# A change to a kernel

A Trainium2 kernel in Tile. Each change is traced through the code before it is run; then its result is given, and at the end why.

## The inputs

From the reference program:

~~~python
D_MODEL = 1024
BATCH = 1
SEQ = 256
DEPTH = 2
GRID_W = 64
CTX_LEN = 256
N_FOURIER_GROUPS = 4
FOURIER_GROUP = 128
FOURIER_WIDTH = N_FOURIER_GROUPS * FOURIER_GROUP
N_Q_HEADS = 8
N_KV_HEADS = 2
HEAD_DIM = 64
GROUP = N_Q_HEADS // N_KV_HEADS
ATTN_WIDTH = N_Q_HEADS * HEAD_DIM
KV_WIDTH = N_KV_HEADS * HEAD_DIM
WINDOW = 128
BLOCK = 128
ROPE_BASE = 10000.0
OFF_Q = FOURIER_WIDTH
OFF_K = OFF_Q + ATTN_WIDTH
OFF_V = OFF_K + KV_WIDTH
OFF_G = OFF_V + KV_WIDTH
IN_WIDTH = OFF_G + 2 * D_MODEL
D_FF_DENSE = 2816
N_EXPERTS = 8
TOP_K = 2
D_FF_EXPERT = 3584
N_DENSE = (DEPTH + 1) // 2
N_MOE = DEPTH // 2
N_MOD = 6
EPS = 1e-6
NEG = -1e30
kernel_name = "hybrid_fourier_swa_moe_dit"
_drawn_inputs = setup_inputs
def setup_inputs(seed: int = 0) -> dict:
    key = jax.random.key(seed)
    ks = jax.random.split(key, 21)
    f32 = jnp.float32
    nrm = lambda k, shp, s: jax.random.normal(k, shp, f32) * s
    D = D_MODEL
    return {
        "x": nrm(ks[0], (BATCH, SEQ, D), 1.0),
        "c": nrm(ks[1], (BATCH, D), 1.0),
        "ctx": nrm(ks[2], (BATCH, CTX_LEN, D), 1.0),
        "c_ctx": nrm(ks[3], (D,), 1.0),
        "w_mod": nrm(ks[4], (DEPTH, D, N_MOD * D), 0.5 * D ** -0.5),
        "b_mod": nrm(ks[5], (DEPTH, N_MOD * D), 0.02),
        "norm1_g": 1.0 + nrm(ks[6], (DEPTH, D), 0.02),
        "norm2_g": 1.0 + nrm(ks[7], (DEPTH, D), 0.02),
        "w_in": nrm(ks[8], (DEPTH, D, IN_WIDTH), D ** -0.5),
        "sink": nrm(ks[9], (DEPTH, N_Q_HEADS), 0.5),
        "w_fourier": nrm(ks[10], (DEPTH, FOURIER_WIDTH, D), FOURIER_WIDTH ** -0.5),
        "w_attn": nrm(ks[11], (DEPTH, ATTN_WIDTH, D), ATTN_WIDTH ** -0.5),
        "w_out": nrm(ks[12], (DEPTH, D, D), D ** -0.5),
        "w_gate_d": nrm(ks[13], (N_DENSE, D, D_FF_DENSE), D ** -0.5),
        "w_up_d": nrm(ks[14], (N_DENSE, D, D_FF_DENSE), D ** -0.5),
        "w_down_d": nrm(ks[15], (N_DENSE, D_FF_DENSE, D), D_FF_DENSE ** -0.5),
        "w_router": nrm(ks[16], (N_MOE, D, N_EXPERTS), D ** -0.5),
        "w_gate_e": nrm(ks[17], (N_MOE, N_EXPERTS, D, D_FF_EXPERT), D ** -0.5),
        "w_up_e": nrm(ks[18], (N_MOE, N_EXPERTS, D, D_FF_EXPERT), D ** -0.5),
        "w_down_e": nrm(ks[19], (N_MOE, N_EXPERTS, D_FF_EXPERT, D), D_FF_EXPERT ** -0.5),
        "final_g": 1.0 + nrm(ks[20], (D,), 0.02),
    }
def setup_inputs(seed=0):
    import zlib
    import numpy as np
    out = dict(_drawn_inputs(seed))
    spreads = {}
    factors = {'ctx': 2.942, 'norm1_g': 5.73, 'norm2_g': 4.626, 'sink': 8.0, 'final_g': 2.944}
    for name, (base, spread) in spreads.items():
        noise = np.random.default_rng([zlib.crc32(name.encode()), seed]).standard_normal(out[name].shape)
        drawn = base * np.exp(spread * noise) if base else spread * noise
        out[name] = __import__('jax').numpy.asarray(drawn.astype(out[name].dtype))
    for name, factor in factors.items():
        out[name] = (out[name] * factor).astype(out[name].dtype)
    return out
~~~

## The kernel

This version passes the check below. Parts that the changes do not touch are left out, as marked.

~~~python
import itertools
from contextlib import ExitStack
import numpy as np
import concourse.bass as bass
import concourse.tile as tile
from concourse import mybir
from concourse._compat import with_exitstack
from concourse.masks import make_identity
F32 = mybir.dt.float32
F32R = mybir.dt.float32r
I32 = mybir.dt.int32
AF = mybir.ActivationFunctionType
OP = mybir.AluOpType
AX = mybir.AxisListType
PSUM = bass.MemoryType.PSUM
D = 1024
KC = D // 128
# ... lines 18 to 58 left out
N_HLB = 5
NT_ = 3
NTAB = 2 * 256 + 256 + 1024
def ap_of(t, off, pat):
    return bass.AP(tensor=t.tensor, offset=t.offset + off, ap=pat)
@with_exitstack
def hybrid_kernel(ctx, tc, x, c, ctx_in, c_ctx, w_mod, b_mod, norm1_g, norm2_g, w_in, sink, w_fourier,
                  w_attn, w_out, w_gate_d, w_up_d, w_down_d, w_router, w_gate_e, w_up_e, w_down_e,
                  final_g, tabs, out, dbg=None):
    nc = tc.nc
    V, A, P_, G, S = nc.vector, nc.scalar, nc.tensor, nc.gpsimd, nc.sync
    dbg = dbg or {}
    def dump(name, ap):
        if name in dbg:
            S.dma_start(dbg[name], ap)
    const = ctx.enter_context(tc.tile_pool(name="const", bufs=1))
    rawp = ctx.enter_context(tc.tile_pool(name="raw", bufs=2))
# ... lines 76 to 82 left out
    def step(q):
        while bgq[q]:
# ... lines 85 to 87 left out
            except StopIteration:
                bgq[q].pop(0)
# ... lines 90 to 101 left out
    def need(l, unit):
        while done.get((l, unit)) is None and step("mod"):
            pass
    class Stream:
        def __init__(self, units, hlp, look, raw_ahead):
# ... lines 107 to 116 left out
            for _ in range(raw_ahead):
                self.load()
        def load(self):
            if self.loaded == len(self.units):
                return
            n, parts = self.units[self.loaded]
            pool, tag = next(self.slots)
            t = pool.tile([128, 8, 256], F32, name="raw", tag=tag)
            k0 = 0
            for ap, nk in parts:
                S.dma_start(t[:, k0:k0 + nk, :], ap)
                k0 += nk
            self.raw[self.loaded] = t
            self.loaded += 1
        def split(self):
# ... lines 132 to 138 left out
            lo = self.hlp.tile([128, 8, 128], F32R, name="wl", tag="wl")
            A.activation(h[:, :n, :], src, AF.Copy)
            self.limb[i] = (h, lo)
            self.split_n += 1
            self.owed = lambda: V.tensor_tensor(lo[:, :n, :], src, h[:, :n, :].bitcast(F32), op=OP.subtract)
        def low(self):
            if self.owed is None:
# ... lines 146 to 149 left out
            if k == 1:
                del self.raw[ui]
                self.load()
# ... lines 153 to 156 left out
        def take(self):
            while self.split_n <= self.next:
                self.split()
            if self.split_n == self.next + 1:
                self.low()
            r = self.limb.pop(self.next)
            self.next += 1
            return r
    def wcols(w, off_rows, n, c0, width):
        return ap_of(w, off_rows * width + c0, [[width, 128], [128 * width, n], [1, 256]])
    def mm3(stream, ps, wh, wl, ks, acts, start=True, stop=True):
# ... lines 168 to 174 left out
        stream.ahead()
    cvec = const.tile([128, KC, 2], F32, name="cvec")
    cld = const.tile([128, 2, KC], F32, name="cld")
    S.dma_start(cld[:, 0, :], ap_of(c, 0, [[KC, 128], [1, KC]]))
    S.dma_start(cld[:, 1, :], ap_of(c_ctx, 0, [[KC, 128], [1, KC]]))
# ... lines 180 to 182 left out
    G.memset(ones, 1.0)
    one_col = const.tile([128, 15], F32, name="one_col")
    G.memset(one_col, 0.0)
    G.memset(one_col[:, 7:8], 1.0)
    mhalf = const.tile([128, 4], F32, name="mhalf")
    G.memset(mhalf, -0.5)
    A.activation(cvec.rearrange("p k v -> p v k"), cld, AF.Silu)
    xT = const.tile([128, KC, T2], F32, name="xT")
    mod = [const.tile([128, 48, 2], F32, name=f"mod{l}") for l in range(2)]
    cols = const.tile([128, 128], F32, name="cols")
    A1 = const.tile([128, KC, 2], F32, name="A1")
    A2 = const.tile([128, KC, 2], F32, name="A2")
    ga = const.tile([128, KC, 2], F32, name="ga")
    sink_b = const.tile([128, 16], F32, name="sink_b")
# ... lines 197 to 203 left out
    def adaln_units(ps_pool, todo, raw_at, nraw, acc_at, nacc, queue, rows=None, may=None):
        total, first, nv0 = sum(t[2] for t in todo), todo[0], todo[0][2]
        gathered = [0, None]
        def finish(l, u, nv, acc):
            if rows:
                while may and not may():
                    yield
                if gathered[1] is None:
# ... lines 212 to 218 left out
                if gathered[0] == total:
                    rw = rows()
                    A.activation(rw[:total, :], ps[:total, :], AF.Copy)
                    yield
                    nu = len(todo)
                    pt = ps_pool.tile([128, 4, nu, nv], F32, name="psm", tag="t", bufs=NT_)
                    for ct in range(4):
                        P_.transpose(pt[:, ct].rearrange("p u v -> p (u v)"),
                                     rw[:total, ct * 128:(ct + 1) * 128], ident[:total, :total])
# ... lines 228 to 236 left out
            ps = ps_pool.tile([128, 4, 2], F32, name="psm", tag="t", bufs=NT_)
# ... lines 238 to 246 left out
        def load(i):
            l, u, nv = todo[i // 8]
            r = raw_at(i)
            queue.dma_start(r, ap_of(w_mod, l * D * NMOD * D + (i % 8) * NMOD * D + u * 512,
                                 [[KC * NMOD * D, 128], [1, 512]]))
            return r
        late = []
        raws = [load(i) for i in range(nraw)]
        yield
        for i in range(8 * len(todo)):
# ... lines 257 to 259 left out
            r = raws.pop(0)
            for v in range(nv):
                s = cvec[:, kc, v:v + 1]
                if kc == 0:
                    V.tensor_scalar(acc[v], r, s, None, op0=OP.mult)
                else:
                    V.scalar_tensor_tensor(acc[v], r, s, acc[v], op0=OP.mult, op1=OP.add)
                yield
            if i + nraw < 8 * len(todo):
                raws.append(load(i + nraw))
# ... lines 270 to 277 left out
            if late and kc == 1:
                yield from finish(*late.pop(0))
        yield
        while late:
            yield from finish(*late.pop(0))
    def scale_cols(dst, l, chunk, gcol, nv):
        V.scalar_tensor_tensor(dst[:, :, :nv], mod[l][:, chunk * 8:chunk * 8 + 8, :nv], 1.0,
                               gcol[:, :, None].to_broadcast([128, 8, nv]), op0=OP.add, op1=OP.mult)
    def gate_cols(l, chunk, factor, nv):
        V.tensor_scalar(ga[:, :, :nv], mod[l][:, chunk * 8:chunk * 8 + 8, :nv], factor, None, op0=OP.mult)
    def make_rstd(src, t0, nt):
        sl = slice(t0, t0 + nt)
        V.tensor_scalar(v4[:, sl], src, 1.0 / D, EPS, op0=OP.mult, op1=OP.add)
        G.tensor_tensor(rstd[:, sl], v4[:, sl], mhalf[:, sl], op=OP.pow)
    def sum_squares(ch, ssum, q, lo, hi):
        if ch == 0:
            A.activation(ssum[:, lo:hi], xT[:, ch, lo:hi], AF.Square)
            return
        A.activation(q, xT[:, ch, lo:hi], AF.Square)
        V.tensor_tensor(ssum[:, lo:hi], ssum[:, lo:hi], q, op=OP.add)
    def stats(ssum, v, ps_pool):
        ps = ps_pool.tile([128, 2], F32, name="pst", tag="t", bufs=NT_)
# ... lines 300 to 303 left out
    class Norm:
        def __init__(self, scale, shift, ring, dg, ps_pool, limbs=None, keep=None, tb=NT_):
            self.scale, self.shift, self.ring, self.dg = scale, shift, ring, dg
            self.limbs, self.keep, self.t, self.n = limbs, keep, {}, 0
            self.psb = ps_pool.tile([128, 512], F32, name="psb", tag="t", bufs=tb)
        def begin(self, v):
            dg = self.dg[:, 2 * v:2 * v + 2, :]
            V.tensor_tensor(dg, ident[:, None, :].to_broadcast([128, 2, 128]),
                            rstd[:, 2 * v:2 * v + 2, None].to_broadcast([128, 2, 128]), op=OP.mult)
            P_.matmul(self.psb[:, v * 256:(v + 1) * 256], ones, dg.rearrange("p t i -> p (t i)"),
# ... lines 314 to 316 left out
        def a(self, ch, v):
            if ch >= KC:
# ... lines 319 to 323 left out
            if self.keep is not None:
                V.scalar_tensor_tensor(t, xT[:, ch, sl], self.scale[:, ch, v:v + 1], self.psb[:, sl],
                                       op0=OP.mult, op1=OP.mult)
                return
            V.tensor_tensor(t, xT[:, ch, sl], self.psb[:, sl], op=OP.mult)
            G.tensor_scalar(t2, t, self.scale[:, ch, v:v + 1], self.shift[:, ch, v:v + 1],
                            op0=OP.mult, op1=OP.add)
        def chunk(self, ch, v):
            self.a(ch + 2, v)
            sl = slice(v * 256, (v + 1) * 256)
            t, t2 = self.t.pop((ch, v))
            if self.keep is not None:
                A.activation(self.keep[:, ch, :], t, AF.Identity, bias=self.shift[:, ch, v:v + 1])
                return
            hh, hl = self.limbs
# ... lines 339 to 341 left out
    def two(n, nk, acts):
        w = [stream.take(), stream.take()]
        ps = [psA.tile([128, 512], F32, name="psp", tag="mm", bufs=3) for _ in range(2)]
        for k in range(nk):
# ... lines 346 to 351 left out
            if k == nk // 2:
                stream.low()
        stream.ahead()
        return ps
    def tail(nk, acts, done_with, hooks):
        w = [stream.take() for _ in range(3)]
        ps = [psA.tile([128, 512], F32, name="psp", tag="mm", bufs=3) for _ in range(3)]
        n = 0
        for v in range(2):
            sl = slice(v * 256, (v + 1) * 256)
            for i, (wh, wl) in enumerate(w):
                for k in range(nk):
# ... lines 364 to 367 left out
                    for f in hooks.get((v, i, k), ()):
# ... lines 369 to 373 left out
    def pair(stream, psA, hh, hl, norm=None, hooks={}):
        w = [stream.take(), stream.take()]
        ps = [psA.tile([128, 512], F32, name="psp", tag="mm", bufs=3) for _ in range(2)]
        for v in range(2) if norm else (None,):
            sl = slice(v * 256, (v + 1) * 256) if norm else slice(0, T2)
            for k in range(KC):
                if norm:
                    norm.chunk(k, v)
                for f in hooks.get((v, k), ()):
                    f()
                if k >= 6 and v != 0 and stream.split_n < len(stream.halves):
                    stream.split()
# ... lines 386 to 388 left out
                for p, (wh, wl) in zip(ps, w):
                    P_.matmul(p[:, sl], wh[:, k, :], hl[:, k, sl], start=False, stop=(k == KC - 1))
        stream.low()
        return ps
    def attention(l, nt, sb, ps_pool, QS, QS_at, KK, VV, o_out, prog):
# ... lines 394 to 397 left out
        def ready(i):
            return i >= len(items) or QS_at.get(2 * items[i][0] + items[i][2], 1 << 30) <= ticks[0]
        def scores(i):
# ... lines 401 to 416 left out
            snk = sink_b[:, l * 8 + h:l * 8 + h + 1]
            V.tensor_scalar(st[:, 1:2], st[:, 0:1], snk, -1.0, op0=OP.max, op1=OP.mult)
# ... lines 419 to 428 left out
        def divide(i):
# ... lines 430 to 434 left out
            V.tensor_scalar(p[:, :n], p[:, :n], st[:, 5:6], None, op0=OP.mult)
        def flip(i):
# ... lines 437 to 441 left out
            hi, lo = PT[j, t]
            pt = ps_pool.tile([128, 4, 128], F32, name="ptr", tag="t", bufs=NT_)
            p = Pt.pop(i)[0]
            for k in range(nk):
                P_.transpose(pt[:, k, :], p[:, k * 128:(k + 1) * 128], ident)
            A.activation(hi[:, :nk, a, :], pt[:, :nk, :], AF.Copy)
            rest.append(lambda: V.tensor_tensor(lo[:, :nk, a, :], pt[:, :nk, :], hi[:, :nk, a, :].bitcast(F32),
                                                op=OP.subtract))
        def values(j, t):
            k0, k1 = keys(t)
            nk = (k1 - k0) // 128
            hi, lo = PT.pop((j, t))
            po = ps_pool.tile([128, 256], F32, name="po", tag="t", bufs=NT_)
            for k in range(nk):
                for src in (hi, lo):
                    P_.matmul(po, VV[:, k0 // 128 + k, j // 2, :], src[:, k, :, :].rearrange("p a q -> p (a q)"),
                              start=(k == 0 and src is hi), stop=(k == nk - 1 and src is lo))
# ... lines 459 to 461 left out
            A.activation(half, po[64:128, :], AF.Copy)
# ... lines 463 to 466 left out
            if t == nt - 1:
                r = o32.pop(j)[:, :nt * 128]
                A.activation(o_out[:, 0, j, :], r, AF.Copy)
# ... lines 470 to 478 left out
        for i, (j, t, a) in enumerate(items):
# ... lines 480 to 483 left out
            if rest:
                rest.pop()()
# ... lines 486 to 492 left out
        rest.pop()()
# ... lines 494 to 497 left out
    def fourier_first(streams, sb, ps_pool, u, nab):
        r = []
        for s in range(streams):
            ps = ps_pool.tile([128, 2, 256], F32, name="psab", tag="mm", bufs=3)
            for k in range(2):
                t0 = s * 256 + k * 128
                P_.matmul(ps[:, k, :], u[:, t0:t0 + 128], four_c, start=True, stop=True)
            ab = sb.tile([128, 2, 256], F32, name="ab", tag="ab", bufs=nab)
            A.activation(ab, ps, AF.Copy)
# ... lines 507 to 509 left out
    def fourier_second(abs_, g, ps_pool, f_out):
        for s, ab in enumerate(abs_):
# ... lines 512 to 517 left out
            A.activation(f_out[:, 0, g, sl], ps, AF.Copy)
            V.tensor_tensor(f_out[:, 1, g, sl], ps, f_out[:, 0, g, sl].bitcast(F32), op=OP.subtract)
    def mixer_units(l):
        base = l * D * IN_W
        def win(c0):
            return (8, [(ap_of(w_in, base + c0, [[IN_W, 128], [128 * IN_W, 8], [1, 256]]), 8)])
        def sq(w, rows, c0):
            return ap_of(w, l * rows * D + c0, [[D, 128], [128 * D, rows // 128], [1, 256]])
# ... lines 526 to 535 left out
    def dense_units():
        us = []
        for a, b in PARTS:
            for j in range(a, b, 2):
                for w in (w_gate_d, w_up_d):
                    us.append((8, [(ap_of(w, j * 128, [[FF_D, 128], [128 * FF_D, 8], [1, 256]]), 8)]))
            for f2 in range(4):
                us.append((b - a, [(ap_of(w_down_d, a * 128 * D + f2 * 256,
                                          [[D, 128], [128 * D, b - a], [1, 256]]), b - a)]))
        return us
    tabp = A_st.enter_context(tc.tile_pool(name="tabp", bufs=1))
    four_c = tabp.tile([128, 256], F32, name="four_c")
    masks = tabp.tile([128, 2, 128], F32R, name="masks")
    ident_r = tabp.tile([128, 128], F32R, name="ident_r")
    tab = []
    def load_tab():
        tab.clear()
        for i, o_ in enumerate((0, 768, 1280)):
            tab.append(tabp.tile([128, 512], F32, name=f"tab{i}", tag="tab", bufs=3))
            S.dma_start(tab[i], ap_of(tabs, o_, [[NTAB, 128], [1, 512]]))
    rope = lambda i: tab[0][:, i * 256:(i + 1) * 256]
    four_t = lambda a, k: tab[1 + a][:, k * 256:(k + 1) * 256]
    hlp = A_st.enter_context(tc.tile_pool(name="hl", bufs=4))
    rA = A_st.enter_context(tc.tile_pool(name="rA", bufs=2))
    hh0 = rA.tile([128, KC, T2], F32R, name="hh", tag="r16")
    hl0 = rA.tile([128, KC, T2], F32R, name="hl", tag="r16")
    psA = A_st.enter_context(tc.tile_pool(name="psA", bufs=2, space=PSUM))
    with ExitStack() as st:
        ld = st.enter_context(tc.tile_pool(name="ld", bufs=1))
        rows = ld.tile([128, 128], F32, name="rows")
        mraw, part, hx, xin, early, early_w = {}, {}, {}, {}, [], []
        big = lambda nm: ld.tile([128, 2048], F32, name=nm, tag="big", bufs=4)
        def mload(c):
            mraw[c] = big("mraw").rearrange("p (k n) -> p k n", k=8)
            for i in range(2):
                S.dma_start(mraw[c][:, :, i * 128:(i + 1) * 128],
                            ap_of(w_mod, i * D + c * 128, [[KC * NMOD * D, 128], [NMOD * D, 8], [1, 128]]))
        def xload(s):
            src = (x, ctx_in)[s]
            xin[s] = big("xin").rearrange("p (t n) -> p t n", t=2)
            S.dma_start(xin[s], ap_of(src, 0, [[D, 128], [128 * D, 2], [1, D]]))
        tx = ld.tile([128, KC, T2], F32, name="tx")
        c4 = ld.tile([128, KC, 4], F32R, name="c4")
        A.activation(c4[:, :, 0:2], cvec, AF.Copy)
        V.tensor_tensor(c4[:, :, 2:4], cvec, c4[:, :, 0:2].bitcast(F32), op=OP.subtract)
        both = ld.tile([4, 2], F32, name="both")
        V.tensor_tensor(both, ident[0:4, 0:2], ident[0:4, 2:4], op=OP.add)
# ... lines 583 to 601 stand in the diff
            to_mod(c, pc)
        def on_dve(c, k0=0, k1=8):
            if k0 == 0:
                part[c] = [ld.tile([128, 256], F32, name="acc", tag=f"acc{v}", bufs=1) for v in range(2)]
            for kc in range(k0, k1):
                for v in range(2):
                    sc, acc = cvec[:, kc, v:v + 1], part[c][v]
                    if kc == 0:
                        V.tensor_scalar(acc, mraw[c][:, kc, :], sc, None, op0=OP.mult)
                    else:
                        V.scalar_tensor_tensor(acc, mraw[c][:, kc, :], sc, acc, op0=OP.mult, op1=OP.add)
        def dve_cols(c):
            pc = psA.tile([128, 2, 2], F32, name="psm", tag="t", bufs=NT_)
            for i in range(2):
                for v in range(2):
                    P_.matmul(pc[:, i, v:v + 1], part[c][v][:, i * 128:(i + 1) * 128], ones[:, 0:1],
                              start=True, stop=True)
            to_mod(c, pc)
        def to_mod(c, pc):
            for i in range(2):
                j = i * 8 + c
                V.tensor_tensor(mod[0][:, j, :], pc[:, i, :], bcol(0)[:, j:j + 1].to_broadcast([128, 2]), op=OP.add)
            V.scalar_tensor_tensor(A1[:, c, :], mod[0][:, 8 + c, :], 1.0, g1col(0)[:, c:c + 1].to_broadcast([128, 2]),
                                   op0=OP.add, op1=OP.mult)
        def x_in(s):
            for t in range(2):
                junk = tx[:, 2 * t:2 * t + 2, :].rearrange("p a b -> p (a b)")
                A.activation(junk, xin[s][:, t, :], AF.Square, accum_out=ss4[:, 2 * s + t:2 * s + t + 1])
                for q in range(2):
                    pt = psA.tile([128, 4, 128], F32, name="pt", tag="s", bufs=2)
                    for k in range(4):
                        P_.transpose(pt[:, k, :], xin[s][:, t, (4 * q + k) * 128:(4 * q + k + 1) * 128], ident)
                    t0 = s * 256 + t * 128
                    dst = xT[:, 4 * q:4 * q + 4, t0:t0 + 128]
                    if q == 0 or s == 0:
                        V.tensor_copy(dst, pt)
                    else:
                        A.activation(dst, pt, AF.Copy)
            make_rstd(ss4[:, 2 * s:2 * s + 2], 2 * s, 2)
        def over_tokens(v):
            if v == 0:
                hx["psb"] = psA.tile([128, 512], F32, name="psb", tag="mm", bufs=3)
            dg = ld.tile([128, 2, 128], F32, name="dg", tag="dg", bufs=2)
            V.tensor_tensor(dg, ident[:, None, :].to_broadcast([128, 2, 128]),
                            rstd[:, 2 * v:2 * v + 2, None].to_broadcast([128, 2, 128]), op=OP.mult)
            P_.matmul(hx["psb"][:, v * 256:(v + 1) * 256], ones, dg.rearrange("p t i -> p (t i)"),
                      start=True, stop=True)
        def scaled_x(c0, c1, eng):
            for c in range(c0, c1):
                if eng is G:
                    if "sbb" not in hx:
                        hx["sbb"] = ld.tile([128, 512], F32, name="sbb", tag="sbb", bufs=1)
                        A.activation(hx["sbb"], hx["psb"], AF.Copy)
                    eng.tensor_tensor(tx[:, c, :], xT[:, c, :], hx["sbb"], op=OP.mult)
                else:
                    eng.tensor_tensor(tx[:, c, :], xT[:, c, :], hx["psb"], op=OP.mult)
        def normed(c, eng):
            t2 = ld.tile([128, 512], F32, name="t2", tag="t2", bufs=2)
            for v in range(2):
                vs = slice(v * 256, (v + 1) * 256)
                eng.tensor_scalar(t2[:, vs], tx[:, c, vs], A1[:, c, v:v + 1], mod[0][:, c, v:v + 1],
                                  op0=OP.mult, op1=OP.add)
                A.activation(hh0[:, c, vs], tx[:, c, vs], AF.Identity, bias=mod[0][:, c, v:v + 1],
                             scale=A1[:, c, v:v + 1])
            V.tensor_tensor(hl0[:, c, :], t2, hh0[:, c, :].bitcast(F32), op=OP.subtract)
        def take():
            early_w.append(stream.take())
            early.append(psA.tile([128, 512], F32, name="psp", tag="mm", bufs=3) if len(early) < 3 else
                         psA.tile([128, 512], F32, name="psq", tag="s", bufs=2))
        def prods(tiles, chunks):
            for i in tiles:
                wh, wl = early_w[i]
                for k in chunks:
                    P_.matmul(early[i], wh[:, k, :], hh0[:, k, :], start=(k == 0), stop=False)
                    P_.matmul(early[i], wl[:, k, :], hh0[:, k, :], start=False, stop=False)
                    P_.matmul(early[i], wh[:, k, :], hl0[:, k, :], start=False, stop=(k == KC - 1))
        def small():
            S.dma_start(rows[0:96, :], ap_of(b_mod, 0, [[128, 96], [1, 128]]))
            S.dma_start(rows[96:112, :], ap_of(norm1_g, 0, [[128, 16], [1, 128]]))
            S.dma_start(rows[112:128, :], ap_of(norm2_g, 0, [[128, 16], [1, 128]]))
        def gain_cols():
            pr = psA.tile([128, 128], F32, name="pr", tag="t", bufs=NT_)
            P_.transpose(pr, rows, ident)
            V.tensor_copy(cols, pr)
        def make_masks():
            V.tensor_copy(ident_r, ident)
            mk = ld.tile([128, 2, 128], F32, name="mk")
            G.memset(mk, 0.0)
            G.affine_select(out=mk[:, 0, :], in_=mk[:, 0, :], pattern=[[-1, 128]], base=0,
                            channel_multiplier=1, compare_op=OP.is_ge, fill=NEG)
            G.affine_select(out=mk[:, 1, :], in_=mk[:, 1, :], pattern=[[1, 128]], base=0,
                            channel_multiplier=-1, compare_op=OP.is_ge, fill=NEG)
            V.tensor_copy(masks, mk)
        stream = Stream(mixer_units(0) + dense_units() + mixer_units(1), hlp, 3, 0)
        xload(0)
# ... lines 697 to 757 stand in the diff
        n = T2 if l == 0 else TL
        hh, hl = limbs
        attn_st = ExitStack()
        def proj(nn):
            wh, wl = stream.take()
            ps = psA.tile([128, 512], F32, name="psp", tag="mm", bufs=3)
            mm3(stream, ps[:, :nn], wh, wl, range(8), [(hh[:, k, :nn], hl[:, k, :nn]) for k in range(8)])
            return ps
        pre = list(pre)
        lp = mixer_st[l].enter_context(tc.tile_pool(name=f"lp{l}", bufs=1))
        at = attn_st.enter_context(tc.tile_pool(name=f"attn{l}", bufs=1))
        KK = [[at.tile([128, T2], F32R, name=f"kk{kv}{i}") for i in range(2)] for kv in range(NKV)]
        VV = at.tile([128, 4, NKV, 128], F32R, name="VV")
        QS = {}
        def rotate(dst, ps, nn, scale):
            raw = at.tile([128, 256], F32, name="rraw", tag="rr", bufs=2)
            sh = at.tile([128, 256], F32, name="rsh", tag="rr", bufs=2)
            A.activation(raw, ps[:, :256], AF.Copy, scale=scale)
            if nn > 256:
                A.activation(dst[:, 256:nn], ps[:, 256:nn], AF.Copy, scale=scale)
            V.stream_shuffle(sh, raw, [(j + 16) % 32 for j in range(32)])
            V.tensor_tensor(raw, raw, rope(0), op=OP.mult)
            V.tensor_tensor(sh, sh, rope(1), op=OP.mult)
            V.tensor_tensor(dst[:, :256], raw, sh, op=OP.add)
        def q_tile(j):
            ps = pre.pop(0) if pre else proj(n)
            q = lp.tile([128, 512], F32, name="q", tag=f"q{j % 2}", bufs=1)
            rotate(q, ps, n, 0.125)
            pending.append(lambda: q_limbs(j, q))
        def q_limbs(j, q):
            for a in range(2):
                QS_at[2 * j + a] = ticks[0] + LAG[l]
                s_ = QS[2 * j + a] = at.tile([128, n], F32R, name="qs", tag="qs", bufs=4)
                me, ot = slice(a * 64, a * 64 + 64), slice(64 - a * 64, 128 - a * 64)
                A.activation(s_[me, :], q[me, :n], AF.Copy)
                V.tensor_tensor(s_[ot, :], q[me, :n], s_[me, :].bitcast(F32), op=OP.subtract)
        def settle():
            while pending:
                pending.pop(0)()
# ... lines 797 to 800 left out
        A.activation(vt, psv, AF.Copy)
        for kv in range(NKV):
            hi, lo = KK[kv]
            src = slice(kv * 64, kv * 64 + 64)
            for d in (src, slice(64 - kv * 64, 128 - kv * 64)):
                A.activation(hi[d, :], kt[src, :], AF.Copy)
                V.tensor_tensor(lo[d, :], kt[src, :], hi[src, :].bitcast(F32), op=OP.subtract)
        pace.update(PACE[l])
        q_tile(0)
        pv = psA.tile([128, 4, NKV, 64], F32, name="pv", tag="t", bufs=NT_)
# ... lines 811 to 813 left out
        A.activation(VV[:, :, :, 0:64], pv, AF.Copy)
# ... lines 815 to 818 left out
        bgq["attn"].append(attention(l, n // 128, at, psA, QS, QS_at, KK, VV, o, prog))
        q_tile(1)
        U, AB = {}, {}
        def u_tile(g):
            ps = proj(n)
            U[g] = lp.tile([128, 512], F32, name="U", tag="U", bufs=2)
            A.activation(U[g][:, :n], ps[:, :n], AF.Copy)
            settle()
        def first(g):
            AB[g] = fourier_first(n // 256, lp, psA, U.pop(g), 2)
        def second(g):
            fourier_second(AB.pop(g), g, psA, ft)
# ... lines 831 to 848 left out
        def gate(pool, tag, bufs, width=512):
# ... lines 850 to 853 left out
        def halves(src):
            for k in range(2):
                wh, wl = stream.take()
                for i in range(2):
                    ps = psA.tile([128, 512], F32, name="psp", tag="mm", bufs=3)
                    mm3(stream, ps[:, :n], wh, wl, range(i * 4, i * 4 + 4),
# ... lines 860 to 862 left out
        for p in range(2):
            for i, ps in halves(ft):
# ... lines 865 to 868 left out
                A.activation(yf[f][:, :n], ps[:, :n], AF.Copy)
# ... lines 870 to 875 left out
            for i in range(4):
                f = 4 * p + i
                t = gate(lp, "q0", 1)
                V.scalar_tensor_tensor(yf[f][:, :n], t[:, :n], 1.0, yf[f][:, :n], op0=OP.add, op1=OP.mult)
# ... lines 880 to 888 left out
        yh = mg.tile([128, KC, n], F32R, name="yh")
        yl = mg.tile([128, KC, n], F32R, name="yl")
        for p in range(2):
            th = [gate(mg, "th", 4, n) for _ in range(4)]
            for i, ps in halves(o):
                f = 4 * p + i
                y = mg.tile([128, n], F32, name="y1", tag="y1", bufs=1)
                V.scalar_tensor_tensor(y, th[i][:, :n], 1.0, ps[:, :n], op0=OP.add, op1=OP.mult)
                V.tensor_tensor(y, y, yf[f][:, :n], op=OP.add)
                A.activation(yh[:, f, :], y, AF.Copy)
# ... lines 899 to 903 left out
    def residual(f, ps, v):
        sl = slice(v * 256, (v + 1) * 256)
        V.scalar_tensor_tensor(xT[:, f, sl], ps[:, sl], ga[:, f, v:v + 1], xT[:, f, sl], op0=OP.mult, op1=OP.add)
    def products(n, nk, acts, ssum, q, first_f, last_f, square=True, after=None):
# ... lines 908 to 919 left out
        for f in range(f, last_f):
            wh, wl = stream.take()
            ps = psA.tile([128, 512], F32, name="psp", tag="mm", bufs=3)
            mm3(stream, ps[:, :n], wh, wl, range(nk), [acts(k) for k in range(nk)])
            done_with(f, ps)
    def tail_and_pair(nk, acts, ssum, q, scale, shift, ring, dg, hh, hl):
        norm = Norm(scale, shift, ring, dg, psA, limbs=(hh, hl))
# ... lines 927 to 929 left out
        tail(nk, acts, done_with, {(0, 2, 0): [stream.split],
                                   (1, 0, nk - 2): [lambda: stats(ssum, 0, psA)],
                                   (1, 1, 1): [stream.split],
                                   (1, 1, nk - 1): [lambda: norm.begin(0)]})
        return pair(stream, psA, hh, hl, norm, {(0, 3): [lambda: stats(ssum, 1, psA)],
                                                (0, 6): [lambda: norm.begin(1)]})
    with ExitStack() as st:
# ... lines 937 to 939 left out
        bgq["mod"].append(adaln_units(psA, [(0, u, 2) for u in (4, 5)], lambda i: mx_[2 + i % 2], 2,
                                      lambda i: mx_[:2], 1, G))
        def more_mod():
            ring = r16.tile([128, 8, T2], F32, name="ring", tag="ro")
            bgq["mod"].append(adaln_units(psA, [(0, u, 2) for u in range(6, 10)], lambda i: ring[:, i % 8, :], 8,
                                          lambda i: (mx_[:2], mx_[2:])[i % 2], 2, S,
                                          lambda: rw_of[0].tile([8, 512], F32, name="rw", tag="rw"),
# ... lines 947 to 956 left out
        hh = rA.tile([128, KC, T2], F32R, name="hh2", tag="r16")
        hl = rA.tile([128, KC, T2], F32R, name="hl2", tag="r16")
# ... lines 959 to 963 left out
        load_tab()
        dump("x1", xT)
        modp2 = st.enter_context(tc.tile_pool(name="modp2", bufs=1, side="right"))
        pace["mod"] = 0.5
        for todo in ([(0, u, 2) for u in range(10, 12)], [(1, u, 2) for u in range(4)],
                     [(1, u, 1) for u in range(4, 12)]):
            bgq["mod"].append(adaln_units(
                psA, todo, lambda i: modp2.tile([128, 512], F32, name="rawm", tag="rawm", bufs=8), 8,
                lambda i: [modp2.tile([128, 512], F32, name="acc", tag="acc", bufs=4) for _ in range(2)], 2, S,
                lambda: modp2.tile([8, 512], F32, name="rw", tag="rw")))
# ... lines 974 to 976 left out
        for a, b in PARTS:
            ah = r16.tile([128, 8, T2], F32R, name="ah", tag="ro")
            al = r16.tile([128, 8, T2], F32R, name="al", tag="ro")
            for j in range(a, b, 2):
                sg = []
                for br in range(2):
                    for k in range(2):
                        if j == 0 and br == 0:
                            ps = first[k]
                        else:
                            wh, wl = stream.take()
                            ps = psA.tile([128, 512], F32, name="psp", tag="mm", bufs=3)
                            mm3(stream, ps, wh, wl, range(8), [(hh[:, i, :], hl[:, i, :]) for i in range(8)])
# ... lines 990 to 993 left out
                        else:
                            i = j - a + k
                            t = ff.tile([128, 512], F32, name="af", tag="af", bufs=2)
                            V.tensor_tensor(t, sg[k], ps, op=OP.mult)
                            A.activation(ah[:, i, :], t, AF.Copy)
# ... lines 999 to 1007 left out
        hh = rA.tile([128, KC, T2], F32R, name="hh", tag="r16")
        hl = rA.tile([128, KC, T2], F32R, name="hl", tag="r16")
# ... lines 1010 to 1012 left out
        dump("x2", xT)
    rawx = ctx.enter_context(tc.tile_pool(name="rawx", bufs=2, side="right"))
    stream.slots = itertools.cycle([(rawx, "rawx")] * 2 + [(rawp, "raw")] * 2)
    stream.load()
    stream.load()
    def load_unit(pool_tag, ap):
        t = pool_tag[0].tile([128, 2048], F32, name="raw", tag=pool_tag[1])
        S.dma_start(t.rearrange("p (k n) -> p k n", k=ap.shape[1]), ap)
        return t
    wr = const.tile([128, KC, NE], F32, name="wr")
    S.dma_start(wr, ap_of(w_router, 0, [[NE, 128], [128 * NE, KC], [1, NE]]))
    slot = rawx.tile([128, 2, 128], F32, name="slot", bufs=1)
    G.iota(slot.rearrange("p a b -> p (a b)"), pattern=[[1, 256]], base=0, channel_multiplier=0,
           allow_small_or_imprecise_dtypes=True)
    before = rawx.tile([128, NE, NE], F32, name="before", bufs=1)
    G.affine_select(out=before, in_=ones[:, 0:64].rearrange("p (a b) -> p a b", a=NE),
                    pattern=[[1, NE], [-1, NE]], base=0, channel_multiplier=0, compare_op=OP.is_gt, fill=0.0)
    rt1 = lambda shape, nm: rawx.tile(shape, F32, name=nm, bufs=1)
    w_scaled, w_shift = rt1([128, KC, NE], "w_scaled"), rt1([128, KC, NE], "w_shift")
# ... lines 1032 to 1034 left out
    xl = xT[:, :, 256:512].rearrange("p c (t i) -> p c t i", t=2)
    upto = rawx.tile([128, 128], F32, name="upto", bufs=1)
    G.affine_select(out=upto, in_=ones, pattern=[[1, 128]], base=0, channel_multiplier=-1,
                    compare_op=OP.is_gt, fill=0.0)
    def one_hot(d, e, base):
        for t in range(2):
            V.tensor_scalar(d[:, t, :], slot[:, base // 128, :], pos[:, t, e:e + 1], sel[:, t, e:e + 1],
                            op0=OP.is_equal, op1=OP.mult)
    with ExitStack() as st:
        r16 = st.enter_context(tc.tile_pool(name="r8", bufs=2))
        srow, hrow = [], []
        def rows_of_norm(mg):
            scale_cols(A2, 1, 4, g2col(1), 1)
            V.tensor_tensor(w_scaled, wr, A2[:, :, 0:1].to_broadcast([128, KC, NE]), op=OP.mult)
            V.tensor_tensor(w_shift, wr, mod[1][:, 24:32, 0:1].to_broadcast([128, KC, NE]), op=OP.mult)
# ... lines 1050 to 1055 left out
            pb = psA.tile([128, NE], F32, name="pb", tag="t", bufs=NT_)
# ... lines 1057 to 1059 left out
            for rows, col in ((srow, A2[:, :, 0:1]), (hrow, mod[1][:, 24:32, 0:1])):
                for q in range(2):
                    dg = mg.tile([128, 4, 128], F32, name="dg", tag="dg")
                    V.tensor_tensor(dg, ident[:, None, :].to_broadcast([128, 4, 128]),
                                    col[:, 4 * q:4 * q + 4].to_broadcast([128, 4, 128]), op=OP.mult)
                    for _ in range(4):
                        yield
                    p = psA.tile([128, 4, 128], F32, name="prow", tag="t", bufs=NT_)
                    P_.matmul(p, ones, dg, start=True, stop=True)
                    A.activation(rows[q], p, AF.Copy)
# ... lines 1070 to 1076 left out
        first_raw = [load_unit((raw2, "raw2"), ap_of(w_gate_e, 0, [[FF_E, 128], [128 * FF_E, 4], [1, 512]]))]
# ... lines 1078 to 1085 left out
        pl = [psA.tile([128, NE], F32, name="pl", tag="s", bufs=2) for _ in range(2)]
        px = {}
        def logits(f):
            for t in range(2):
                P_.matmul(pl[t], xT[:, f, t * 128:(t + 1) * 128], w_scaled[:, f, :],
                          start=(f == 0), stop=(f == KC - 1))
        def by_tokens(f):
            for t in range(2):
                if f % 4 == 0:
                    px[t] = psA.tile([128, 4, 128], F32, name="px", tag="t", bufs=NT_)
                P_.transpose(px[t][:, f % 4, :], xT[:, f, t * 128:(t + 1) * 128], ident)
        def scaled(q, t):
            V.tensor_tensor(xa[t][q], px[t], srow[q], op=OP.mult)
            A.activation(xl[:, 4 * q:4 * q + 4, t, :], px[t], AF.Copy)
# ... lines 1100 to 1114 left out
        stats(ssum, 0, psA)
        scaled(1, 1)
        for t in range(2):
            V.scalar_tensor_tensor(lg[:, t, :], pl[t], rstd[:, t:t + 1], lgb, op0=OP.mult, op1=OP.add)
        me = lg[:, :, :, None].to_broadcast([128, 2, NE, NE])
        ot = lg[:, :, None, :].to_broadcast([128, 2, NE, NE])
        V.tensor_tensor(cmp, ot, me, op=OP.is_gt)
        V.tensor_tensor(eq, ot, me, op=OP.is_equal)
        V.tensor_tensor(eq, eq, before[:, None].to_broadcast([128, 2, NE, NE]), op=OP.mult)
        V.tensor_tensor(cmp, cmp, eq, op=OP.add)
        V.tensor_reduce(rank, cmp, AX.X, OP.add)
        V.tensor_scalar(sel, rank, 1.5, None, op0=OP.is_lt)
        pp = psA.tile([128, 3, NE], F32, name="pp", tag="t", bufs=NT_)
# ... lines 1128 to 1132 left out
        def normed(t):
            for q in range(2):
                x_ = xa[t][q].rearrange("p k i -> p (k i)")
                V.scalar_tensor_tensor(x_, x_, rstd[:, t:t + 1], hrow[q].rearrange("p k i -> p (k i)"),
                                       op0=OP.mult, op1=OP.add)
                A.activation(th[:, t, q * 512:(q + 1) * 512], x_, AF.Copy)
        normed(0)
        normed(1)
# ... lines 1141 to 1151 left out
        dump("x3", xT)
    A_st.close()
    with ExitStack() as st:
        raw3 = st.enter_context(tc.tile_pool(name="raw3", bufs=N_RAW3, side="right"))
        hlB = st.enter_context(tc.tile_pool(name="hlB", bufs=N_HLB))
# ... lines 1157 to 1159 left out
        ga2b = xT[:, :, 0:128]
        fgb = xT[:, :, 128:256]
        def expert_units():
            us = []
            blocks = [(e, b) for e in range(NE) for b in range(NB)]
            for j in range(len(blocks) + 1):
                if j < len(blocks):
                    e, b = blocks[j]
                    for w in (w_gate_e, w_up_e):
                        for q in range(2):
                            us.append(ap_of(w, (e * D + q * 512) * FF_E + b * 512,
                                            [[FF_E, 128], [128 * FF_E, 4], [1, 512]]))
                if j > 0:
                    e, b = blocks[j - 1]
                    for q in range(2):
                        us.append(ap_of(w_down_e, (e * FF_E + b * 512 + q * 256) * D,
# ... lines 1176 to 1178 left out
        class Flow:
            def __init__(self, first=()):
# ... lines 1181 to 1185 left out
                while self.n_load < len(slots_of):
                    self.load()
            def load(self):
                i = self.n_load
                if i < len(self.us):
                    self.raw[i] = load_unit(slots_of[i % len(slots_of)], self.us[i])
                    self.n_load += 1
            def split(self):
                i = self.n_split
                if i < 2 * len(self.us):
                    r = self.raw[i // 2][:, (i % 2) * 1024:(i % 2) * 1024 + 1024]
                    h = hlB.tile([128, 1024], F32R, name="eh", tag="eh")
                    lo = hlB.tile([128, 1024], F32R, name="el", tag="el")
                    A.activation(h, r, AF.Copy)
                    V.tensor_tensor(lo, r, h.bitcast(F32), op=OP.subtract)
                    self.limb[i] = (h, lo)
                    self.n_split += 1
                    if i % 2:
                        del self.raw[i // 2]
                        self.load()
            def take(self, look=N_HLB - 2):
                while self.n_split <= min(self.next + look, 2 * len(self.us) - 1):
                    self.split()
                r = self.limb.pop(self.next)
                self.next += 1
                return r
# ... lines 1212 to 1214 left out
        def weights():
# ... lines 1216 to 1219 left out
            V.tensor_tensor(comb, comb, sel, op=OP.mult)
            V.tensor_reduce(mx, comb, AX.X, OP.add)
            V.reciprocal(mx, mx)
            V.tensor_tensor(comb, comb, mx[:, :, None].to_broadcast([128, 2, NE]), op=OP.mult)
        def rows_of_gates():
            dg = []
            for q in range(2):
                dg.append(ex.tile([128, 4, 128], F32, name="dgx", tag="ych", bufs=2))
                V.tensor_tensor(dg[q], ident[:, None, :].to_broadcast([128, 4, 128]),
                                ga[:, 4 * q:4 * q + 4, 0:1].to_broadcast([128, 4, 128]), op=OP.mult)
            yield
            for q in range(2):
                p = psB.tile([128, 4, 128], F32, name="pgb", tag="t")
                P_.matmul(p, ones, dg[q], start=True, stop=True)
                A.activation(ga2b[:, 4 * q:4 * q + 4, :], p, AF.Copy)
                yield
            S.dma_start(fgb, ap_of(final_g, 0, [[0, 128], [128, KC], [1, 128]]))
        late_weights = [weights]
        def gather(e, base, store):
# ... lines 1239 to 1243 left out
            xs = [ex.tile([128, KC, 128], F32R, name=nm, tag=nm) for nm in ("xh", "xlo")]
            store.update(x=xs)
            for q in range(2):
                for src, xe in zip((th, tl), xs):
# ... lines 1248 to 1253 left out
                    if src is th:
                        A.activation(xe[:, 4 * q:4 * q + 4, :], p, AF.Copy)
# ... lines 1256 to 1258 left out
            if late_weights:
                late_weights.pop()()
# ... lines 1261 to 1272 left out
        def scatter(py, info, last):
            for q in range(2):
# ... lines 1275 to 1278 left out
                V.scalar_tensor_tensor(yt, py[q].rearrange("p (k i) -> p k i", k=4), info["cs"],
                                       ga2b[:, s4, :], op0=OP.mult, op1=OP.mult)
                A.activation(yh, yt, AF.Copy)
# ... lines 1282 to 1292 left out
        def experts(base, flow):
# ... lines 1294 to 1302 left out
            for j in range(len(blocks) + 1):
                if j < len(blocks):
# ... lines 1305 to 1310 left out
                    for br, ps in enumerate((pg, pu)):
                        for q in range(4):
                            wh, wl = flow.take()
# ... lines 1314 to 1392 left out
~~~

## The check

Each version is built for the chip and then run in the instruction-level simulator with its race detector on. The run must end, and the outputs must be finite and agree with the reference within bounds. A version can fail by a data race, a semaphore race, a deadlock, NaN or inf, wrong values, a read of memory that it has not written, or a refusal by the build. The simulator fills memory that was never written with NaN and refuses most reads of bytes that still belong to an earlier tile. Tile gives a tile its slot at its first write; tiles of one tag take their slots in the order in which the code first writes them, while other ready work may be reordered; a deadlock over slots is found when the kernel is built. The race detector takes semaphore waits and drains, with what follows from them, as order. Queue order serves between TensorE's matmuls and transposes, except in the row-tile case below; on another engine it does not order a compute instruction's write after an earlier compute instruction's read, whatever the distance. It also counts as data races, when nothing orders them, two engines on one PSUM bank and 32-partition quadrant, reads included; two matmuls from different row tiles of one tiling mode into one bank and quadrant; and two Pool instructions in which different Q7 cores both read or both write the same 16 partitions, the cores being counted from each operand's start partition. A wait on an engine's compute instruction covers its earlier compute instructions. Most reads of SBUF or PSUM bytes last written under another tensor's name are refused, padding included.

## Change 1, to the kernel above

~~~diff
--- before.py
+++ after.py
@@ -583,19 +583,20 @@
         def limbs(c, eng):
             part[c] = []
             for i in range(2):
-                h = ld.tile([128, 4, 256], F32R, name="mh", tag="mh", bufs=3)
-                lo = ld.tile([128, 4, 256], F32R, name="ml", tag="ml", bufs=3)
+                h = ld.tile([128, 4, 256], F32R, name="mh", tag="mh", bufs=4)
+                lo = ld.tile([128, 4, 256], F32R, name="ml", tag="ml", bufs=4)
                 src = mraw[c][:, 4 * i:4 * i + 4, :]
                 A.activation(h, src, AF.Copy)
                 eng.tensor_tensor(lo, src, h.bitcast(F32), op=OP.subtract)
                 part[c].append((h, lo))
         def on_pe(c):
-            ps = psA.tile([4, 256], F32, name="psg", tag="t", bufs=NT_)
+            ps = hx["g", c] = psA.tile([4, 256], F32, name="psg", tag="t", bufs=NT_)
             for kc in range(8):
                 for z, w in enumerate(part[c][kc // 4]):
                     P_.matmul(ps, c4[:, kc, :], w[:, kc % 4, :], start=(kc == 0 and z == 0), stop=(kc == 7 and z == 1))
+        def columns(c):
             rw = ld.tile([4, 256], F32, name="rw", tag="rw", bufs=2)
-            A.activation(rw, ps, AF.Copy)
+            A.activation(rw, hx.pop(("g", c)), AF.Copy)
             pc = psA.tile([128, 2, 2], F32, name="psm", tag="t", bufs=NT_)
             for i in range(2):
                 P_.matmul(pc[:, i, :], rw[:, i * 128:(i + 1) * 128], both, start=True, stop=True)
@@ -697,61 +698,52 @@
         small()
         xload(1)
         mload(0)
+        mload(1)
         stream.load()
         x_in(0)
         gain_cols()
         over_tokens(0)
         x_in(1)
-        mload(1)
+        mload(2)
+        mload(3)
         over_tokens(1)
         limbs(0, V)
-        scaled_x(0, 2, V)
-        mload(2)
+        scaled_x(0, 1, V)
         on_pe(0)
-        stream.load()
-        scaled_x(2, 8, G)
+        limbs(1, V)
+        columns(0)
+        scaled_x(1, 4, G)
         take()
         take()
         normed(0, V)
-        mload(3)
-        limbs(1, V)
-        on_pe(1)
-        prods((0, 1), (0,))
-        normed(1, G)
-        mload(4)
-        on_dve(2)
-        prods((0, 1), (1,))
-        mload(5)
-        take()
-        take()
-        dve_cols(2)
-        normed(2, G)
-        limbs(3, V)
-        on_pe(3)
-        prods((0, 1), (2,))
-        normed(3, G)
-        prods((2, 3), (0, 1, 2))
-        on_dve(4)
-        mload(6)
-        prods((0, 1, 2, 3), (3,))
-        mload(7)
-        load_tab()
-        S.dma_start(four_c, ap_of(tabs, 512, [[NTAB, 128], [1, 256]]))
-        S.dma_start(sink_b, ap_of(sink, 0, [[0, 128], [1, 16]]))
-        dve_cols(4)
-        normed(4, G)
-        limbs(5, V)
-        on_pe(5)
-        normed(5, G)
-        prods((0, 1, 2, 3), (4,))
-        limbs(6, V)
-        on_pe(6)
-        normed(6, G)
-        prods((0, 1, 2, 3), (5,))
-        limbs(7, V)
-        on_pe(7)
-        normed(7, V)
-        prods((0, 1, 2, 3), (6, 7))
+        for c in range(1, KC + 2):
+            if c == 2:
+                stream.load()
+            if c + 3 < KC:
+                mload(c + 3)
+            if c == 4:
+                load_tab()
+                S.dma_start(four_c, ap_of(tabs, 512, [[NTAB, 128], [1, 256]]))
+                S.dma_start(sink_b, ap_of(sink, 0, [[0, 128], [1, 16]]))
+            if c + 1 < KC:
+                limbs(c + 1, V)
+            if c < KC:
+                on_pe(c)
+            if c > 1 and c - 2 < KC:
+                prods((0, 1), (c - 2,))
+            if c == 4:
+                take()
+                take()
+                prods((2, 3), (0, 1))
+            if c < KC:
+                columns(c)
+                normed(c, V)
+            if c > 3 and c < 7:
+                scaled_x(c, c + 1, G)
+            if c >= 4 and c - 2 < KC:
+                prods((2, 3), (c - 2,))
+            if c == 6:
+                scaled_x(7, 8, V)
         make_masks()
     dump("xT", xT)
     def mixer(l, limbs, r16, psk, psv, when_mixed=None, when_merging=None, pre=()):
~~~

### Trace

1. The diff, hunk by hunk.
 - `limbs`: tags `mh` and `ml` go from 3 to 4 slots, each tile [128, 4, 256] at 4 bytes, so 4 KiB more per partition for each tag.
 - `on_pe` is cut in two. The [4, 256] PSUM tile `psg` (tag `t`, 3 slots) is kept in `hx["g", c]`, and the new `columns(c)` pops it, copies it to `rw`, makes `psm` (tag `t`) and ends in `to_mod`.
 - The head: `mload(1)` moves up, `mload(2)` and `mload(3)` follow `x_in(1)` (tag `big`, 4 slots). `scaled_x` is now called as (0,1,V) and (1,4,G).
 - The unrolled chunk sequence becomes `for c in range(1, KC + 2)`, trips 1 to 9. It holds mload, limbs, on_pe, prods, two takes, columns, normed and the remaining scaled_x calls. `on_dve` and `dve_cols` lose their callers.

2. Tag `big`, 4 slots. Are tiles written in an order that needs a slot not yet free? The first writes are xin0, xin1, mraw0, mraw1. mraw2 needs xin0's slot, whose readers are in `x_in(0)`; mraw3 needs xin1's, read in `x_in(1)`. Both calls stand before those loads. On trip 1 mraw4 takes mraw0's slot, whose reader `limbs(0, V)` has been issued. On trip 4 mraw7 takes mraw3's, read by `limbs(3)` on trip 2. No reader of an old tile depends on a newer one, so this tag cannot lock.

3. Tags `mh` and `ml`. limbs(0) takes slots 0 and 1, limbs(1) slots 2 and 3. On trip 1 limbs(2) needs slots 0 and 1, read by `on_pe(0)` before the loop. On trip 6 limbs(7) needs limbs(5)'s, read by `on_pe(5)` on trip 5. The growth of these two tags is 8 KiB per partition; the pools' total cannot be formed, since lines 18 to 58 and others are left out.

4. Tag `t`, 3 banks. `psg` for c is written by on_pe(c), then read by `A.activation(rw, hx.pop(("g", c)), AF.Copy)` in the same trip, or for chunk 0 after `limbs(1, V)`. `psm` follows and is read by `to_mod`. At most two are live per chunk, and each key is popped once. `rw` is written before its matmul reads it, and `both` is written above. This closes on the pop and the `to_mod` reads.

5. Tag `mm`, 3 banks. psb, early[0] and early[1] fill it. On trip 4 `take()` makes early[2] under `mm`, since `len(early) < 3`; its first write is `prods((2, 3), (0, 1))`. It needs psb's bank, yet psb is read again by `scaled_x(7, 8, V)` on trip 6. Does that lock? The late read is `eng.tensor_tensor(tx[:, c, :], xT[:, c, :], hx["psb"], op=OP.mult)` with c = 7. Its inputs are xT and psb, both complete before the loop, and nothing it needs passes through early[2]. It may be scheduled before the blocked matmuls, as ready work. early[3] has tag `s`. So there is a wait, but no cycle in the data is shown.

6. The Stream. One `stream.load()` precedes the takes, and the second is now on trip 2. Takes 0 and 1 use raw unit 0; with `if k == 1:` the unit is dropped and `self.load()` brings unit 1. Trip 2 brings unit 2, and takes 2 and 3 on trip 4 use unit 1. The lines of `split` left out are not judged, but the unit order agrees with the printed ones.

7. Now tx, [128, KC, T2]: who writes chunk c before `normed(c, V)` reads it? The writers are `junk = tx[:, 2 * t:2 * t + 2, :]` with t = 0 and 1, so chunks 0 to 3, and `scaled_x`. Before the loop scaled_x(0,1,V) writes chunk 0 and scaled_x(1,4,G) writes chunks 1, 2 and 3. normed(0), and trips 1, 2 and 3, read chunks 1, 2 and 3 after their writes.
 Trip 4: the order in the body is
 `columns(c)`, `normed(c, V)`, then `if c > 3 and c < 7: scaled_x(c, c + 1, G)`.
 So normed(4, V) is issued first: `eng.tensor_scalar(t2[:, vs], tx[:, c, vs], ...)` and `A.activation(hh0[:, c, vs], tx[:, c, vs], AF.Identity, ...)` both read tx[:, 4, :]. Only afterwards does scaled_x(4, 5, G) write that chunk.

8. Could another call have written chunk 4? The junk squares stop at chunk 3, since 2 * 1 + 2 = 4 is exclusive. The calls of scaled_x are (0,1), (1,4), (c, c+1) for c = 4, 5, 6, and (7,8). None reaches chunk 4 before normed(4). Could the scheduler move the write ahead of the read? Dependencies are recorded in the order in which the code issues accesses, so the later Pool write is a write after a read and must wait for it. Hence every schedule reads chunk 4 unwritten.

9. The same holds on trips 5 and 6 for chunks 5 and 6. Chunk 7 is sound: scaled_x(7, 8, V) is issued on trip 6 and normed(7) on trip 7. The effect on chunk 4 is not only a stale value: tx is one tile whose chunk 4 bytes have never been written under its name, so those bytes hold NaN fill or bytes of some earlier tile.

10. The rest of the loop, briefly. prods((0,1)) runs with k = c - 2 for trips 2 to 9, chunks 0 to 7. prods((2,3)) covers 0 and 1 on trip 4, then 2 on trip 4 to 7 on trip 9. Each group starts at k = 0 and stops at k = 7, each in its own bank. Nothing further fails there.

11. Weighing. The read of tx chunk 4 (then 5 and 6) before any write is certain on every schedule, and it comes earlier than anything downstream such as NaN in the output. The psb wait of step 5 and the space of step 3 are at most possible. The forecast is a read of memory that was never written, met at normed(4, V).

Verdict before the run: it reads memory that it has not written, or goes out of bounds (chance of passing: 3 in 100).

### Result

The version deadlocked.

~~~text
DeadlockException: Deadlock detected!
Tile psp_457 (needed by I-465, InstMatmult from kernel.py::676) is waiting for a slot of tag 'mm' of pool 'psA' (bufs=3); all of that tag's slots are held by psb_165, psp_257, psp_264.
Tile raw_790 (needed by I-791, InstDMACopy from kernel.py::127) is waiting for a slot of tag 'raw' (without tag= or offset=, a tile's tag is its name) of pool 'raw' (bufs=2); all of that tag's slots are held by raw_313, raw_462.
If the tiles on a line above must be live at the same time, raise bufs= for their tag or give some of them another tag.
  line 1381, in kernel: with tile.TileContext(nc) as tc:
~~~

## Trying a fix

The first line of the message says that psp_457, first written by matmul I-465, needs an `mm` bank, while psb_165, psp_257 and psp_264 hold all three. These are psb, early[0] and early[1]; psp_457 is early[2], taken on trip 4. Step 5 dismissed this wait. psb's last read is `scaled_x(7, 8, V)` on trip 6, likely behind `to_mod` of chunk 4 on VectorE. That waits for the matmuls of `columns(4)`, which stand behind I-465. The second line, raw_790 held off by raw_313 and raw_462, is likely the same stop seen from the weight stream. The change moved psb's last read behind the third take. A repair must read psb for chunk 7 before trip 4. Steps 7 to 9 give the same slip in tx: chunks 4 to 6 are scaled after `normed`. Scaling each one trip earlier keeps the loop.

~~~diff
--- before.py
+++ after.py
@@ -739,9 +739,9 @@
                 columns(c)
                 normed(c, V)
-            if c > 3 and c < 7:
-                scaled_x(c, c + 1, G)
+            if c > 2 and c < 6:
+                scaled_x(c + 1, c + 2, G)
             if c >= 4 and c - 2 < KC:
                 prods((2, 3), (c - 2,))
-            if c == 6:
+            if c == 3:
                 scaled_x(7, 8, V)
         make_masks()
~~~

All reads of psb now stand in trip 3 or earlier, so nothing that frees its bank depends on a matmul into early[2]. Trips 3 to 5 write tx chunks 4 to 6 before `normed` reads them on trips 4 to 6, and chunk 7 is written on trip 3. No tile or slot is added. The risk left is the 8 KiB of `mh` and `ml`, or a fault in left-out lines that the deadlock hid; neither seems likely. Chance of passing: 85 in 100.

The patched version passed the check.

The run confirms that the two moved blocks together build and pass; no run tested either block alone, and the patched version was not run on a chip. It cures the fault for the check. "A repair must read psb for chunk 7 before trip 4" is too strong: `hx["sbb"]` could be read instead. "The same slip in tx" is also wrong: the tx fault is a read before a write, not a slot held too long. Given up is the later place of chunks 4 to 7. The reading of the `raw` line guessed at left-out lines.

## Why change 1 failed

The deciding rule comes from the code and the message: a slot frees only after its tile's last access, and here that access was issued after the first write of the tile that needs the slot and likely stood behind work that waits for that write. Before the change, `scaled_x(2, 8, G)` took its copy of psb ahead of all the takes, which protected these lines.

The message does not name the link that kept the late reader back, so the order on VectorE stays likely.

The code shows a second fault, which the deadlock hid: bytes of tx must be written before the instruction that reads them is issued, since a write issued later waits for the read.

On a chip. The build stops while the instructions are being ordered, so no program exists and nothing reaches a chip.

The trace in hindsight. Step 5 went wrong. It listed the right holders and the late reader, then closed on "It may be scheduled before the blocked matmuls, as ready work". That a ready instruction would be taken ahead was assumed. Following the issue order from `prods((2, 3), (0, 1))` through `columns(c)` and `normed(c, V)` to `scaled_x(7, 8, V)` on trip 6 would have shown the likely chain. Step 10's "Nothing further fails there" was false as well: the blocked matmul I-465 is the first product of `prods((2, 3), (0, 1))`. Step 11 then ranked the wait as only possible.

Steps 7 to 9 found a separate fault that the code does show, in tx chunks 4, 5 and 6. Its outcome was never run: the build stopped first, and the patched version writes those chunks one trip earlier. Step 11's error was to put this read first: a slot deadlock at build precedes any simulated read.

To carry over. When a change moves a read of a tile later, in PSUM or SBUF, compare its place with the first write of the tile that needs the same slot. If the read is issued after that write, do not count on the scheduler to hoist it.
